# Filler matmuls on the tensor engine at the end of the projection stage and at the start of the attention stage

A Trainium2 kernel in raw Bass, reviewed for correctness before it was run.

## The reference

~~~python
import math
import jax, jax.numpy as jnp
from jax import lax
import numpy as np
D_MODEL = 1024
BATCH = 1
SEQ = 1024
DEPTH = 1
HEAD_DIM = 64
FOX_HEADS = 8
FOX_WIDTH = FOX_HEADS * HEAD_DIM
MLSTM_HEADS = 8
MLSTM_QK_DIM = 32
MLSTM_V_DIM = 64
MLSTM_QK_WIDTH = MLSTM_HEADS * MLSTM_QK_DIM
MLSTM_V_WIDTH = MLSTM_HEADS * MLSTM_V_DIM
MIX_WIDTH = FOX_WIDTH + MLSTM_V_WIDTH
CONV_WIDTH = 4
FOX_BLOCK = 128
MLSTM_CHUNK = 64
SPLIT_WIDTHS = (FOX_WIDTH, FOX_WIDTH, FOX_WIDTH, FOX_HEADS,
                MLSTM_QK_WIDTH, MLSTM_QK_WIDTH, MLSTM_V_WIDTH,
                MLSTM_HEADS, MLSTM_HEADS, MLSTM_V_WIDTH)
IN_PROJ_WIDTH = sum(SPLIT_WIDTHS)
N_EXPERTS = 32
TOP_K = 4
D_EXPERT = D_MODEL
SWIGLU_ALPHA = 1.702
SWIGLU_LIMIT = 7.0
MOE_BLOCK = 128
NORM_EPS = 1e-5
kernel_name = "hymba_fox_mlstm_moe_layer"
def rms_norm(x, w):
    xf = x.astype(jnp.float32)
    y = xf * lax.rsqrt(jnp.mean(xf * xf, axis=-1, keepdims=True) + NORM_EPS)
    return (y * w.astype(jnp.float32)).astype(x.dtype)
def to_heads(t, n_heads):
    b, s, w = t.shape
    return t.reshape(b, s, n_heads, w // n_heads).transpose(0, 2, 1, 3)
def head_group_norm(t, w):
    b, h, s, d = t.shape
    tf = t.astype(jnp.float32)
    tf = tf * lax.rsqrt(jnp.mean(tf * tf, axis=-1, keepdims=True) + NORM_EPS)
    return tf.transpose(0, 2, 1, 3).reshape(b, s, h * d) * w.astype(jnp.float32)
def causal_depthwise_conv(u, w):
    c = u.shape[-1]
    return lax.conv_general_dilated(
        u, w.astype(u.dtype)[:, None, :], window_strides=(1,),
        padding=[(CONV_WIDTH - 1, 0)], dimension_numbers=('NWC', 'WIO', 'NWC'),
        feature_group_count=c)
def forgetting_attention(q, k, v, log_f):
    seq = q.shape[2]
    cum = jnp.cumsum(log_f, axis=-1)
    scale = 1.0 / math.sqrt(HEAD_DIM)
    outs = []
    for blk in range(seq // FOX_BLOCK):
        start, end = blk * FOX_BLOCK, (blk + 1) * FOX_BLOCK
        qb = q[:, :, start:end].astype(jnp.float32)
        kb = k[:, :, :end].astype(jnp.float32)
        vb = v[:, :, :end].astype(jnp.float32)
        scores = jnp.einsum('bhqd,bhkd->bhqk', qb, kb) * scale
        scores = scores + cum[:, :, start:end, None] - cum[:, :, None, :end]
        q_pos = start + jnp.arange(FOX_BLOCK)
        mask = jnp.arange(end)[None, :] <= q_pos[:, None]
        scores = jnp.where(mask, scores, -jnp.inf)
        probs = jax.nn.softmax(scores, axis=-1)
        outs.append(jnp.einsum('bhqk,bhkd->bhqd', probs, vb))
    return jnp.concatenate(outs, axis=2)
def mlstm_chunkwise(q, k, v, i_pre, log_f):
    b, h, seq, dk = q.shape
    dv = v.shape[-1]
    nc = seq // MLSTM_CHUNK
    k = k * (1.0 / math.sqrt(dk))
    def chunks(t):
        return jnp.moveaxis(t.reshape(t.shape[:2] + (nc, MLSTM_CHUNK) + t.shape[3:]), 2, 0)
    qs, ks, vs = (chunks(t.astype(jnp.float32)) for t in (q, k, v))
    is_, fs = chunks(i_pre), chunks(log_f)
    causal = jnp.tril(jnp.ones((MLSTM_CHUNK, MLSTM_CHUNK), dtype=bool))
    def step(carry, inp):
        c_s, n_s, m = carry
        qc, kc, vc, ic, fc = inp
        bcum = jnp.cumsum(fc, axis=-1)
        dmat = bcum[..., :, None] - bcum[..., None, :] + ic[..., None, :]
        dmat = jnp.where(causal, dmat, -jnp.inf)
        inter = bcum + m[..., None]
        m_t = jnp.maximum(inter, jnp.max(dmat, axis=-1))
        w_inter = jnp.exp(inter - m_t)
        s = jnp.einsum('bhtd,bhsd->bhts', qc, kc) * jnp.exp(dmat - m_t[..., None])
        num = (w_inter[..., None] * jnp.einsum('bhtd,bhde->bhte', qc, c_s)
               + jnp.einsum('bhts,bhse->bhte', s, vc))
        den = w_inter * jnp.einsum('bhtd,bhd->bht', qc, n_s) + jnp.sum(s, axis=-1)
        h_out = num / jnp.maximum(jnp.abs(den), jnp.exp(-m_t))[..., None]
        b_last = bcum[..., -1]
        g = b_last[..., None] - bcum + ic
        m_new = jnp.maximum(b_last + m, jnp.max(g, axis=-1))
        decay = jnp.exp(b_last + m - m_new)
        wk = jnp.exp(g - m_new[..., None])
        c_new = decay[..., None, None] * c_s + jnp.einsum('bhs,bhsd,bhse->bhde', wk, kc, vc)
        n_new = decay[..., None] * n_s + jnp.einsum('bhs,bhsd->bhd', wk, kc)
        return (c_new, n_new, m_new), h_out
    init = (jnp.zeros((b, h, dk, dv), jnp.float32), jnp.zeros((b, h, dk), jnp.float32),
            jnp.zeros((b, h), jnp.float32))
    _, hs = lax.scan(step, init, (qs, ks, vs, is_, fs))
    return jnp.moveaxis(hs, 0, 2).reshape(b, h, seq, dv)
def moe_ffn(h, router_w, router_b, w_gu, b_gu, w_down, b_down):
    bsz, seq, d = h.shape
    n_tok = bsz * seq
    hf = h.reshape(n_tok, d)
    logits = (hf @ router_w).astype(jnp.float32) + router_b.astype(jnp.float32)
    top_v, top_i = lax.top_k(logits, TOP_K)
    gates = jax.nn.softmax(top_v, axis=-1)
    n_slot = n_tok * TOP_K
    buf_len = -(-n_slot // MOE_BLOCK) * MOE_BLOCK + N_EXPERTS * MOE_BLOCK
    n_blocks = buf_len // MOE_BLOCK
    e_flat = top_i.reshape(-1)
    tok_flat = jnp.arange(n_slot, dtype=jnp.int32) // TOP_K
    order = jnp.argsort(e_flat)
    e_sorted, tok_sorted, w_sorted = e_flat[order], tok_flat[order], gates.reshape(-1)[order]
    counts = jnp.bincount(e_flat, length=N_EXPERTS)
    starts = jnp.cumsum(counts) - counts
    padded = ((counts + MOE_BLOCK - 1) // MOE_BLOCK) * MOE_BLOCK
    pad_end = jnp.cumsum(padded)
    pad_start = pad_end - padded
    pos = pad_start[e_sorted] + (jnp.arange(n_slot) - starts[e_sorted])
    buf_tok = jnp.zeros((buf_len,), jnp.int32).at[pos].set(tok_sorted)
    buf_w = jnp.zeros((buf_len,), jnp.float32).at[pos].set(w_sorted)
    block_e = jnp.minimum(
        jnp.searchsorted(pad_end, jnp.arange(n_blocks) * MOE_BLOCK, side='right'), N_EXPERTS - 1)
    def expert_block(args):
        idx, e = args
        xb = hf[idx]
        gu = xb @ w_gu[e] + b_gu[e]
        gate = jnp.minimum(gu[:, :D_EXPERT], SWIGLU_LIMIT)
        up = jnp.clip(gu[:, D_EXPERT:], -SWIGLU_LIMIT, SWIGLU_LIMIT)
        act = (up + 1.0) * (gate * jax.nn.sigmoid(SWIGLU_ALPHA * gate))
        return act @ w_down[e] + b_down[e]
    y = lax.map(expert_block, (buf_tok.reshape(n_blocks, MOE_BLOCK), block_e))
    y = y.reshape(buf_len, d).astype(jnp.float32) * buf_w[:, None]
    out = jnp.zeros((n_tok, d), jnp.float32).at[buf_tok].add(y)
    return out.reshape(bsz, seq, d).astype(h.dtype)
def setup_inputs(seed: int = 0) -> dict:
    key = jax.random.key(seed)
    ks = jax.random.split(key, 20)
    n = jax.random.normal
    L = DEPTH
    return {
        "x": n(ks[0], (BATCH, SEQ, D_MODEL), jnp.float32),
        "attn_norm_w": 1.0 + 0.02 * n(ks[1], (L, D_MODEL), jnp.float32),
        "w_in": n(ks[2], (L, D_MODEL, IN_PROJ_WIDTH), jnp.float32) * D_MODEL ** -0.5,
        "fox_f_bias": 3.0 + 0.5 * n(ks[3], (L, FOX_HEADS), jnp.float32),
        "fox_q_norm_w": 1.0 + 0.02 * n(ks[4], (L, HEAD_DIM), jnp.float32),
        "fox_k_norm_w": 1.0 + 0.02 * n(ks[5], (L, HEAD_DIM), jnp.float32),
        "fox_out_norm_w": 1.0 + 0.02 * n(ks[6], (L, FOX_WIDTH), jnp.float32),
        "mlstm_conv_w": 0.5 * n(ks[7], (L, CONV_WIDTH, 2 * MLSTM_QK_WIDTH), jnp.float32),
        "mlstm_i_bias": 0.1 * n(ks[8], (L, MLSTM_HEADS), jnp.float32),
        "mlstm_f_bias": 3.0 + 0.5 * n(ks[9], (L, MLSTM_HEADS), jnp.float32),
        "mlstm_out_norm_w": 1.0 + 0.02 * n(ks[10], (L, MLSTM_V_WIDTH), jnp.float32),
        "w_out": n(ks[11], (L, MIX_WIDTH, D_MODEL), jnp.float32) * MIX_WIDTH ** -0.5,
        "moe_norm_w": 1.0 + 0.02 * n(ks[12], (L, D_MODEL), jnp.float32),
        "router_w": n(ks[13], (L, D_MODEL, N_EXPERTS), jnp.float32) * D_MODEL ** -0.5,
        "router_b": 0.01 * n(ks[14], (L, N_EXPERTS), jnp.float32),
        "expert_w_gate_up": n(ks[15], (L, N_EXPERTS, D_MODEL, 2 * D_EXPERT), jnp.float32) * D_MODEL ** -0.5,
        "expert_b_gate_up": 0.01 * n(ks[16], (L, N_EXPERTS, 2 * D_EXPERT), jnp.float32),
        "expert_w_down": n(ks[17], (L, N_EXPERTS, D_EXPERT, D_MODEL), jnp.float32) * D_EXPERT ** -0.5,
        "expert_b_down": 0.01 * n(ks[18], (L, N_EXPERTS, D_MODEL), jnp.float32),
    }
def reference(x, attn_norm_w, w_in, fox_f_bias, fox_q_norm_w, fox_k_norm_w, fox_out_norm_w,
              mlstm_conv_w, mlstm_i_bias, mlstm_f_bias, mlstm_out_norm_w, w_out, moe_norm_w,
              router_w, router_b, expert_w_gate_up, expert_b_gate_up, expert_w_down,
              expert_b_down):
    split_at = [int(s) for s in np.cumsum(SPLIT_WIDTHS)[:-1]]
    for layer in range(DEPTH):
        h = rms_norm(x, attn_norm_w[layer])
        proj = h @ w_in[layer]
        (fq, fk, fv, ff, mq, mk, mv, mi, mf, mo) = jnp.split(proj, split_at, axis=-1)
        fq = rms_norm(to_heads(fq, FOX_HEADS), fox_q_norm_w[layer])
        fk = rms_norm(to_heads(fk, FOX_HEADS), fox_k_norm_w[layer])
        fv = to_heads(fv, FOX_HEADS)
        fox_log_f = jax.nn.log_sigmoid(
            (ff + fox_f_bias[layer]).astype(jnp.float32)).transpose(0, 2, 1)
        fox_y = head_group_norm(forgetting_attention(fq, fk, fv, fox_log_f),
                                fox_out_norm_w[layer])
        qk = jax.nn.silu(causal_depthwise_conv(jnp.concatenate([mq, mk], axis=-1),
                                               mlstm_conv_w[layer]))
        mq, mk = qk[..., :MLSTM_QK_WIDTH], qk[..., MLSTM_QK_WIDTH:]
        m_i = (mi + mlstm_i_bias[layer]).astype(jnp.float32).transpose(0, 2, 1)
        m_log_f = jax.nn.log_sigmoid(
            (mf + mlstm_f_bias[layer]).astype(jnp.float32)).transpose(0, 2, 1)
        m_h = mlstm_chunkwise(to_heads(mq, MLSTM_HEADS), to_heads(mk, MLSTM_HEADS),
                              to_heads(mv, MLSTM_HEADS), m_i, m_log_f)
        mlstm_y = head_group_norm(m_h, mlstm_out_norm_w[layer]) * jax.nn.sigmoid(
            mo.astype(jnp.float32))
        mixed = jnp.concatenate([fox_y, mlstm_y], axis=-1).astype(x.dtype)
        x = x + mixed @ w_out[layer]
        h2 = rms_norm(x, moe_norm_w[layer])
        x = x + moe_ffn(h2, router_w[layer], router_b[layer], expert_w_gate_up[layer],
                        expert_b_gate_up[layer], expert_w_down[layer], expert_b_down[layer])
    return x
_drawn_inputs = setup_inputs
def setup_inputs(seed=0):
    import zlib
    import numpy as np
    out = dict(_drawn_inputs(seed))
    spreads = {}
    factors = {'mlstm_i_bias': 8.0, 'expert_b_gate_up': 8.0, 'expert_b_down': 8.0}
    for name, (base, spread) in spreads.items():
        noise = np.random.default_rng([zlib.crc32(name.encode()), seed]).standard_normal(out[name].shape)
        drawn = base * np.exp(spread * noise) if base else spread * noise
        out[name] = __import__('jax').numpy.asarray(drawn.astype(out[name].dtype))
    for name, factor in factors.items():
        out[name] = (out[name] * factor).astype(out[name].dtype)
    return out
~~~

## The kernel before

This version passed the check below.

Parts that the change does not touch are left out, as marked.

~~~python
import math
import concourse.bass as bass
from concourse import mybir
P = 128
D = 1024
S = 1024
TT = S // P
KT = D // P
H = 8
HD = 64
QK = 32
AUG = HD + 2
SC = 2 * HD
VA = HD + 1
NE = 32
TOPK = 4
CH = 512
W_IN = 3096
EPS = 1e-5
ALPHA = 1.702
LIMIT = 7.0
NEG = -1e30
UN = 64
NW = 3 * UN
SBMAX = S * TOPK // UN + NE
SLOTS = (SBMAX + 2) * UN
SSB = S * TOPK // NW + NE
NCH = 6
GU = 4
HC = CH // 2
C_FQ, C_FK, C_FV, C_FF, C_MQ, C_MV, C_MI, C_MF, C_MO = 0, 512, 1024, 1536, 1544, 2056, 2568, 2576, 2584
def layer_kernel(nc, A, out):
    f32, f32r, i32, u32 = mybir.dt.float32, mybir.dt.float32r, mybir.dt.int32, mybir.dt.uint32
    ALU, ACT, AX = mybir.AluOpType, mybir.ActivationFunctionType, mybir.AxisListType
    X = AX.X
    base = (nc.sbuf_base + 63) // 64 * 64
    KB = 1024
    A_X = base
    A_W = A_X + 64 * KB
    A_RAW = A_W + 64 * KB
    A_E = A_RAW + 48 * KB
# ... lines 42 to 53 left out
    XH = rx.take("XH", [P, KT, S], f32r)
    XL = rx.take("XL", [P, KT, S], f32r)
    r1w = Region(A_W, 48 * KB)
    WH1 = r1w.take("WH1", [P, KT, CH], f32r)
    RW = r1w.take("RW", [P, KT, CH])
    WL1 = r1w.take("WL1", [P, KT, CH], f32r)
    QRAW = Region(A_W + 16 * KB, 12 * KB).take("QRAW", [P, 3, H, 2, HD])
    KRAW = [Region(A_W + 28 * KB, 4 * KB).take("KRAW0", [P, H, 2, HD])]
    rw = Region(A_W, 64 * KB)
    WH = rw.take("WH", [P, 2, KT, CH], f32r)
    WL = rw.take("WL", [P, 2, KT, CH], f32r)
    RAW = Region(A_RAW, 48 * KB).take("RAW", [P, 3, KT, CH])
# ... lines 66 to 68 left out
    A_CONST = ext.at
# ... lines 70 to 77 left out
    A_TR = ext.at
    TR = ext.take("TR", [P, TT, P])
# ... lines 80 to 86 left out
    MY = Region(A_RAW, 16 * KB).take("MY", [P, TT, CH])
    r1a = Region(A_W + 48 * KB, 16 * KB)
    CV = r1a.take("CV", [P, 2, S])
    SG = r1a.take("SG", [P, 2, S])
    r2a = Region(A_W + 48 * KB, 16 * KB)
    KTOK = r2a.take("KTOK", [P, 2, 2 * P])
    QZ = r2a.take("QZ", [P, H, P])
    WT = r2a.take("WT", [P, H, P])
    PT = r2a.take("PT", [P, H, P])
# ... lines 96 to 99 left out
    U = Region(A_RAW + 16 * KB, 17 * KB).take("U", [P, 4, S + 3])
    QKT = U[:, :, 3:S + 3]
    r1c = Region(A_RAW + 32 * KB, 16 * KB)
    wb1 = r1c.take("wb1", [P, D])
    GH = r1c.take("GH", [P, KT, P], f32r)
    GL = r1c.take("GL", [P, KT, P], f32r)
    R = r1c.take("R", [P, S])
# ... lines 107 to 109 left out
    KA = r3x.take("KA", [P, H, S], f32r)
    KB_ = r3x.take("KB", [P, H, S], f32r)
    CROW, MROW, STK = HD, HD + 2, HD + 2 + 2 * H
    EARLY = 5
    r2d = Region(A_RAW + 32 * KB + 64, 12 * KB - 64)
    MBC = r2d.take("MBC", [P, 2, H, P])
# ... lines 116 to 121 left out
    SR = 3
# ... lines 123 to 128 left out
    VAU = r1.take("VAU", [P, 2, H, VA])
    MOS = r1.take("MOS", [P, 2, CH])
    CST = r1.take("CST", [P, 2, 4 * VA])
# ... lines 132 to 137 left out
    MB = r1.take("MB", [P, TT + 1, H])
    bank_pairs = [nc.alloc_psum_tensor(f"banks{2 * i}_{2 * i + 1}", [P, 2 * CH], f32) for i in range(4)]
# ... lines 140 to 142 left out
    def dram(name, shape, dt=f32):
        return nc.dram_tensor(name, shape, dt, kind="Internal").ap()
# ... lines 145 to 155 left out
    def sem(name):
        held.append(nc.alloc_semaphore(name))
# ... lines 158 to 178 left out
    def inv_root(pool, link, o, sums, n):
        link(pool.tensor_scalar(o, sums, 1.0 / n, EPS, ALU.mult, ALU.add))
        return pool.tensor_tensor(o, o, half[:, 0:o.shape[1]], ALU.pow)
    def transposes_of(pe, t, src, s_free, s_done):
        if t >= 2:
            pe.wait_ge(s_free, t - 1)
        for g in range(2):
            b = ps[2 * (t % 2) + g]
# ... lines 187 to 200 left out
    KINDS = ("mv", "qk", "mo", "q", "k", "v")
    COLS = (C_MV, C_MQ, C_MO, C_FQ, C_FK, C_FV)
    LATE = [(n, j) for n in range(2, len(KINDS)) for j in range(TT)]
    NL = len(LATE)
# ... lines 205 to 209 left out
    OUTS = [("mv", j) for j in range(TT)] + [("g", 0), ("g", 1)] + [("qk", j) for j in range(TT)]
# ... lines 211 to 214 left out
    OUT_OF = {x: i for i, x in enumerate(OUTS)}
    READER = {"kt": "act", "g": "dve", "q": "dve", "k": "dve", "v": "act", "mv": "act", "qk": "act", "mo": "act"}
    RING = 4
    FREED = []
    for i, (kind, _) in enumerate(OUTS):
        FREED.append((READER[kind], len([x for x in OUTS[:i + 1] if READER[x[0]] == READER[kind]])))
    STAGED = [x for x in OUTS if x[0] not in ("g", "qk", "kt")]
    STAGE_OF = {x: i for i, x in enumerate(STAGED)}
    NORMED = {x: i for i, x in enumerate(x for x in OUTS if x[0] in ("q", "k"))}
# ... lines 224 to 227 left out
    AFTER = range(2 * NL, STEP0 + (TT + 1) * SLOTS_A_STEP)
    def stage12():
# ... lines 230 to 236 left out
        s_out = sem("s1_out")
        s_free = {"dve": sem("s1_freed_dve"), "act": sem("s1_freed_act")}
        s_sq, s_ssq, s_rsq = sem("s1_sq"), sem("s1_ssq"), sem("s1_rsq")
        s_hq, s_lq, s_hsent, s_cn, s_dC = (sem("s1_" + n) for n in ("hq", "lq", "hsent", "cneg", "dC"))
# ... lines 241 to 259 left out
        def stored(eng, x):
            i = STAGE_OF[x]
            eng.wait_ge(s_sent[i % SR], 16 * len([y for y in STAGED[i % SR:i + 1:SR] if y not in NORMED]))
        with nc.Block() as block:
            @block.sync
            def _(sp):
# ... lines 266 to 268 left out
                def store(x):
                    kind, j = x
                    i = STAGE_OF[x]
                    if kind in ("q", "k"):
                        sp.wait_ge(s_lq, NORMED[x] + 1)
                        sp.dma_start((dQ if kind == "q" else dK)[tok(j), :], parts[:].bitcast(f32).rearrange("p h a d -> p (h a d)")).then_inc(s_hsent, 16)
                        return
                    sp.wait_ge(s_free["act"], FREED[OUT_OF[x]][1])
                    to = {"v": dV, "mv": dMV, "mo": dMO}[kind]
                    sp.dma_start(to[tok(j), :], stage[:, i % SR].rearrange("p h c -> p (h c)")).then_inc(s_sent[i % SR], 16)
# ... lines 279 to 317 left out
                def raw_keys(t):
                    if t == 1:
                        sp.wait_ge(s_hsent, 16 * len(NORMED))
                    if t >= 2:
                        sp.wait_ge(s_out, OUT_OF["kt", (t - 2, 1)] + 1)
                    sp.dma_start(KRAW[t % 2][:].rearrange("p h a d -> p (h a d)"), dK[tok(t), :]).then_inc(s_kraw[t % 2], 16)
                def raw_rows(j):
                    if j == 0:
                        sp.wait_ge(s_w, 4 * len(KINDS))
                        sp.wait_ge(s_hsent, 16 * (TT + 1))
                        raw_keys(0)
# ... lines 329 to 334 left out
                    if 3 <= j < EARLY + 3:
                        t = j - 3
                        sp.wait_ge(s_free["act"], FREED[OUT_OF["kt", (t, 1)]][1])
                        sp.dma_start(KA[0:HD, :, tok(t)].bitcast(f32), KB_[0:HD, :, tok(t)].bitcast(f32)).then_inc(s_kaug, 16)
                    if j == 4:
                        sp.wait_ge(s_out, OUT_OF["v", 3] + 1)
                        sp.dma_start(KA[CROW:CROW + 2, :, 0:CH].bitcast(f32), dC[:, :, 0:CH]).then_inc(s_kaug, 16)
                sp.dma_start(xin[:, 0], x2[tok(0), :]).then_inc(s_x[0], 16)
                sp.dma_start(wb1[:], A["attn_norm_w"][0].partition_broadcast(P)).then_inc(s_wb, 16)
# ... lines 344 to 355 left out
                for j in range(4):
                    sp.dma_start(cw[:, j], A["mlstm_conv_w"][0, j].rearrange("(c p) -> p c", p=P), allow_slow_non_contiguous=True).then_inc(s_cw, 16)
                for j in range(TT):
                    if j == 1:
# ... lines 360 to 364 left out
                for u in range(NL):
                    n, j = LATE[u]
                    if j == 1 and n + 1 < len(KINDS):
                        sp.wait_ge(s_w, 4 * (n + 1))
                        weights(n + 1)
# ... lines 370 to 381 left out
                for i in range(SR):
                    sp.wait_ge(s_sent[i], 16 * len([y for y in STAGED[i::SR] if y not in NORMED]))
            @block.gpsimd
            def _(pool):
# ... lines 386 to 420 left out
                def root(x):
                    i = NORMED[x]
                    pool.wait_ge(s_ssq, i + 1)
                    if i >= 2:
                        pool.wait_ge(s_free["dve"], 2 + i - 1)
                    inv_root(pool, link, rsq[:, i % 2], ssq[:, i % 2], HD).then_inc(s_rsq, 1)
                def scale(x):
                    pool.wait_ge(s_free["dve"], FREED[OUT_OF[x]][1])
                    v = stage[:, STAGE_OF[x] % SR]
                    w = bc(qkw[:, NORMED[x] // TT, :].unsqueeze(1), [P, H, HD])
# ... lines 431 to 476 left out
            def _(act):
                link = chain(act, "s1_act")
                def split_hi(n, q):
                    act.wait_ge(s_raw[q], 16 * (n + 1))
                    if n >= 1:
                        if q < 3:
                            act.wait_ge(s_wused, 3 * (n - 1) + q + 1)
                        else:
                            act.wait_ge(s_out, OUT_OF[KINDS[n - 1], TT - 1] + 1)
                    act.activation(WH1[:, 2 * q:2 * q + 2], RW[:, 2 * q:2 * q + 2], ACT.Copy).then_inc(s_whi, 1)
                def squares_in(t):
                    act.wait_ge(s_x[t], 16)
# ... lines 489 to 491 left out
                def evict(x, fn):
# ... lines 493 to 495 left out
                    staged_wait(act, i)
                    act.activation(stage[:, i % SR].rearrange("p h c -> p (h c)"), ps[4 + o % RING][:], fn).then_inc(s_free["act"], 1)
                def sigmoid(c):
                    act.wait_ge(s_cv, c + 1)
# ... lines 500 to 538 left out
                for t in range(TT):
                    squares_in(t)
                    if t >= 1:
                        hi_of(act, t - 1, s_tp, s_hi, XH)
                        if t <= 4:
                            split_hi(0, t - 1)
                hi_of(act, TT - 1, s_tp, s_hi, XH)
                act.wait_ge(s_gw, 96)
                act.activation(GH[:], graw[:], ACT.Copy).then_inc(s_ghi, 1)
                for j in range(TT):
# ... lines 549 to 551 left out
                    evict(("mv", j), ACT.Copy)
                act.wait_ge(s_free["dve"], 2)
                link(act.activation(lf[:], zg[:], ACT.Abs))
                link(act.activation(lf[:], lf[:], ACT.Exp, scale=-1.0))
                act.activation(lf[:], lf[:], ACT.Ln, bias=onec[:, 0:1]).then_inc(s_ln, 1)
                for j in range(TT):
# ... lines 558 to 562 left out
                    if j == 0:
                        act.wait_ge(s_uz, 1)
                    act.activation(U[:, j // 2, 3 + (j % 2) * CH:3 + (j % 2 + 1) * CH], ps[4 + o % RING][:], ACT.Copy).then_inc(s_free["act"], 1)
                    if j in (4, 6):
                        sigmoid((j - 4) // 2)
# ... lines 568 to 583 left out
                def keys_out(t):
                    for g in range(2):
                        o = OUT_OF["kt", (t, g)]
                        act.wait_ge(s_out, o + 1)
                        act.activation(KB_[:, 4 * g:4 * g + 4, tok(t)], ps[4 + o % RING][:].rearrange("p (h c) -> p h c", h=4), ACT.Copy).then_inc(s_free["act"], 1)
                for u in range(NL):
                    n, j = LATE[u]
                    kind = KINDS[n]
                    for hf in range(2):
                        piece(*slot(2 * u + hf))
                        before_last = late(u - 2) if u >= 2 else None
                        if hf == 1 and before_last in NORMED:
                            rounded(before_last)
                        if j == TT - 1 and n + 1 < len(KINDS):
                            split_hi(n + 1, 2 * hf)
                            split_hi(n + 1, 2 * hf + 1)
                    if kind in ("q", "k"):
# ... lines 601 to 603 left out
                        if i >= 1:
                            act.wait_ge(s_ssq, i)
                        act.activation(sq[:], ps[4 + o % RING][:], ACT.Square).then_inc(s_sq, 1)
                    else:
                        if early_keys(u) is not None:
# ... lines 609 to 613 left out
            def _(dve):
                link = chain(dve, "s1_dve")
                def split_lo(n, q):
                    dve.wait_ge(s_whi, 4 * n + q + 1)
                    ks = slice(2 * q, 2 * q + 2)
                    dve.tensor_tensor(WL1[:, ks], RW[:, ks], WH1[:, ks].bitcast(f32), ALU.subtract).then_inc(s_w, 1)
                def conv(c):
                    dve.wait_ge(s_u_freed, FREED[OUT_OF["qk", 2 * c + 1]][1])
                    v = CV[:, c % 2]
                    link(dve.tensor_scalar(v, U[:, c, 3:S + 3], cw[:, 3, c:c + 1], None, ALU.mult))
# ... lines 624 to 699 left out
                def normed(x):
                    i, o = NORMED[x], OUT_OF[x]
                    staged_wait(dve, STAGE_OF[x])
                    dve.wait_ge(s_rsq, i + 1)
                    dve.tensor_tensor(stage[:, STAGE_OF[x] % SR], ps[4 + o % RING][:].rearrange("p (h c) -> p h c", h=H),
                                      bc(rsq[:, i % 2].unsqueeze(2), [P, H, HD]), ALU.mult).then_inc(s_free["dve"], 1)
                def rest(x):
                    dve.wait_ge(s_hq, NORMED[x] + 1)
                    hi = 0 if x[0] == "k" else 1
                    dve.tensor_tensor(parts[:, :, 1 - hi], stage[:, STAGE_OF[x] % SR], parts[:, :, hi].bitcast(f32), ALU.subtract).then_inc(s_lq, 1)
                s_u_freed = s_free["act"]
                dve.wait_ge(s_wb, 16)
                for t in range(TT):
# ... lines 713 to 715 left out
                    if t >= 1:
                        lo_of(dve, t - 1, s_hi, s_hT, XH, XL)
                        if t <= 4:
                            split_lo(0, t - 1)
                lo_of(dve, TT - 1, s_hi, s_hT, XH, XL)
                dve.wait_ge(s_ghi, 1)
                dve.tensor_tensor(GL[:], graw[:], GH[:].bitcast(f32), ALU.subtract).then_inc(s_g, 1)
                for q in range(4):
                    split_lo(1, q)
                for g in range(2):
                    o = OUT_OF["g", g]
                    dve.wait_ge(s_out, o + 1)
                    dve.tensor_scalar(zg[:, g * CH:(g + 1) * CH], ps[4 + o % RING][:], gb[:, 0:1], None, ALU.add).then_inc(s_free["dve"], 1)
                dve.wait_ge(s_ln, 1)
                link(dve.scalar_tensor_tensor(out=lf[:], in0=zg[:], scalar=0.0, in1=lf[:], op0=ALU.min, op1=ALU.subtract))
# ... lines 731 to 761 left out
                for u in range(NL):
                    n, j = LATE[u]
                    x, last = (KINDS[n], j), late(u - 1) if u >= 1 else None
                    for hf in range(2):
                        piece(*slot(2 * u + hf))
                        if hf == 0 and last in NORMED:
                            normed(last)
                        if j == TT - 1 and n + 1 < len(KINDS):
                            split_lo(n + 1, 2 * hf)
                            split_lo(n + 1, 2 * hf + 1)
# ... lines 772 to 779 left out
            def _(pe):
                def group(x, between=None):
                    kind, j = x
                    o = OUT_OF[x]
                    n = KINDS.index(kind)
                    if o >= RING:
                        e, c = FREED[o - RING]
                        pe.wait_ge(s_free[e], c)
                    b = ps[4 + o % RING]
                    for k in range(KT):
                        if between is not None and k % 4 == 0:
# ... lines 791 to 793 left out
                        if kind == "qk":
                            c, cols = tok(j // 2), slice((j % 2) * CH, (j % 2 + 1) * CH)
                            last = mm3(pe, b[:], WH1[:, k, c], WL1[:, k, c], XH[:, k, cols], XL[:, k, cols], k == 0, k == KT - 1)
                        else:
                            last = mm3(pe, b[:], XH[:, k, tok(j)], XL[:, k, tok(j)], WH1[:, k], WL1[:, k], k == 0, k == KT - 1)
                        if j == TT - 1 and k in (1, 3, 5):
                            last.then_inc(s_wused, 1)
# ... lines 801 to 815 left out
                def from_state(t):
                    pe.wait_ge(s_ktok, t + 1)
                    for g in range(2):
                        last = pe.matmul(ps[2 + g][:, 0:4 * VA], QKT[:, g, tok(t)], CST[:, g], start=True, stop=True)
                    last.then_inc(s_int, 1)
                def scores(t):
# ... lines 822 to 824 left out
                    for g in range(2):
                        last = pe.matmul(ps[g][:], QKT[:, 2 + g, tok(t)], QZ[:, 4 * g:4 * g + 4].rearrange("p h c -> p (h c)"), start=True, stop=True)
                    last.then_inc(s_S, 1)
                def from_chunk(t):
# ... lines 829 to 831 left out
                    for h in range(H):
                        last = pe.matmul(ps[2 + h // 4][:, (h % 4) * VA:(h % 4 + 1) * VA], PT[:, h], VAU[:, t % 2, h], start=True, stop=True)
                    last.then_inc(s_intra, 1)
                def update(t):
                    pe.wait_ge(s_kw, t + 1)
                    pe.wait_ge(s_num, t + 1)
                    for g in range(2):
                        last = pe.matmul(ps[2 + g][:, 0:4 * VA], kw[:, g * P:(g + 1) * P], VAU[:, t % 2, 4 * g:4 * g + 4].rearrange("p h c -> p (h c)"), start=True, stop=True)
                    last.then_inc(s_upd, 1)
                def piece(t, s):
                    if t is None:
# ... lines 843 to 848 left out
                        if s == -3:
                            pe.wait_ge(s_e, 2)
                            pe.matmul(ps[2][:, 0:TT * H], last_row[:], TR[:, :, 64:64 + H], start=True, stop=True).then_inc(s_mb, 1)
                    elif t < TT:
                        if s == 1:
                            keys(t)
                        if s == 2:
                            from_state(t)
                            scores(t)
                        if s == 4:
                            from_chunk(t)
                        if s == 5:
                            update(t)
                pe.wait_ge(s_c, 2)
                for t in range(4):
                    turned(t)
                for j in range(TT):
                    pe.wait_ge(s_hT, j + 1)
                    group(("mv", j))
                    if j + 4 < TT:
                        turned(j + 4)
                pe.wait_ge(s_g, 1)
                for g in range(2):
                    o = OUT_OF["g", g]
                    e, c = FREED[o - RING]
                    pe.wait_ge(s_free[e], c)
                    cols = slice(g * CH, (g + 1) * CH)
                    for k in range(KT):
                        last = mm3(pe, ps[4 + o % RING][:], GH[:, k], GL[:, k], XH[:, k, cols], XL[:, k, cols], k == 0, k == KT - 1)
                    last.then_inc(s_out, 1)
                for j in range(TT):
                    group(("qk", j))
                def turn_keys(t):
                    pe.wait_ge(s_kraw[t % 2], 16 * (t // 2 + 1))
                    for g in range(2):
                        o = OUT_OF["kt", (t, g)]
                        e, c = FREED[o - RING]
                        pe.wait_ge(s_free[e], c)
                        for i in range(4):
                            last = pe.transpose(ps[4 + o % RING][:, i * P:(i + 1) * P], KRAW[t % 2][:, 4 * g + i].rearrange("p a d -> p (a d)"), ident[:])
                        last.then_inc(s_out, 1)
                def inside(u, hf):
                    piece(*slot(2 * u + hf))
                    if hf == 1 and early_keys(u) is not None:
                        turn_keys(early_keys(u))
                for u in range(NL):
                    group(late(u), lambda hf: inside(u, hf))
    QA = r3x.take("QA", [P, 2, H, CH], f32r)
    QB = r3x.take("QB", [P, 2, H, CH], f32r)
    MIX = Region(A_RAW + 16 * KB, 16 * KB).take("MIX", [P, TT, CH])
    r3r = Region(A_RAW + 32 * KB, 16 * KB)
    qks = [r3r.take("qks0", [P, 2, H, 2, HD]), Region(A_RAW + 24 * KB, 8 * KB).take("qks1", [P, 2, H, 2, HD])]
    OE = r3r.take("OE", [P, 2, CH])
    r3t = Region(A_TR, 4 * KB)
    fw = r3t.take("fw", [P, CH])
    sq4 = r3t.take("sq4", [P, 2, 4, HD])
    r3e = Region(E0, left - (E0 - A_E))
    VT = r3e.take("VT", [P, TT, H, VA])
    hots = Region(r3e.at, 4 * KB).take("hots", [P, H, P])
    PR = r3e.take("PR", [P, 2, CH])
    identR = r3e.take("identR", [P, P], f32r)
    causR = r3e.take("causR", [P, P], f32r)
    causTR = r3e.take("causTR", [P, P], f32r)
    mcol = r3e.take("mcol", [P, 2, STK], f32r)
    nmax = r3e.take("nmax", [P, 2, H])
    rl = r3e.take("rl", [P, 2, 4])
    fsum = r3e.take("fsum", [P, 2, 4])
    zeros = r3e.take("zeros", [P, 2 * P])
    GROUPS = [(t, h, n) for t, n in ((0, 8), (1, 4), (2, 2), (3, 2)) for h in range(0, H, n)]
    def group_view(g):
        t, h, n = GROUPS[g]
        per = n // 2
        w = bank_pairs[g % 3].rearrange("p (b c) -> p b c", b=2)[:, :, 0:per * (t + 1) * P]
        return w.rearrange("p b (h c) -> p (b h) c", h=per) if t < 2 else w
    HALF = H // 2
    def later_maximum(m):
        return 4 + m // HALF, 4 + m // HALF % 4, HALF * (m // (4 * HALF)) + m % HALF
    UNITS = [(s, h, j) for s in range(2) for h in range(H) for j in range(4 * s + 4)]
    UNIT_OF = {x: u for u, x in enumerate(UNITS)}
    NU = len(UNITS)
    LASTS = {UNIT_OF[s, h, 4 * s + 3]: s * H + h for s in range(2) for h in range(H)}
    NHEAD = 2 * H
    def split_after(u):
        q, r = divmod(u - UNIT_OF[1, 5, 2], 6)
        return q if r == 0 and 0 <= q < 4 else None
    def maxima_after(u):
        if u < 28:
            return range(4 * u // 7, 4 * (u + 1) // 7)
        return range(16 + (u - 28) // 2, 17 + (u - 28) // 2) if u < 60 and u % 2 == 0 else range(0)
    def prepared_after(u):
        k = u // 7
        return (5 + k, u % 7 // 2) if u < 21 and u % 7 % 2 == 0 else None
    def rows_after(u):
# ... lines 942 to 944 left out
    TURNS = [("prep", t, i) for t in range(2) for i in (2, 3)]
# ... lines 946 to 959 left out
    TURN_OF = {x: n for n, x in enumerate(TURNS)}
    BY_ACT = {x: n for n, x in enumerate(x for x in TURNS if x[0] != "out")}
    s_wr = [[nc.alloc_semaphore(f"s4_raw{c}{q}") for q in range(4)] for c in range(2)]
# ... lines 963 to 973 left out
    WRAW = [r4x.take("WRAW0", [P, KT, CH])]
    XT = r4x.take("XT", [P, 2, 2, KT, P], f32r)
# ... lines 976 to 992 left out
    NUM = SBMAX + 4
# ... lines 994 to 1027 left out
    G = Region(A_CONST + 2 * P * 4, KB).take("G", [P, TT, NE])
    MAGIC = 12582912.0
# ... lines 1030 to 1033 left out
    VH = r6.take("VH", [P, 3, KT, CH], f32r)
    A2 = r6.take("A2", [P, KT, 2 * NW], f32r)
    T2 = r6.take("T2", [P, KT, 2 * NW], f32r)
    VL = r6.take("VL", [P, 3, KT, CH], f32r)
# ... lines 1038 to 1056 left out
    HK = KT // 2
    TOP = ALPHA * LIMIT / (1.0 + math.exp(-ALPHA * LIMIT))
    s_raw = [[nc.alloc_semaphore(f"s6_raw{i}{hf}") for hf in range(2)] for i in range(3)]
    s_hi, s_w = nc.alloc_semaphore("s6_hi"), nc.alloc_semaphore("s6_w")
    s_ic, s_xg = nc.alloc_semaphore("s6_ic"), [nc.alloc_semaphore(f"s6_xg{h}") for h in range(2)]
# ... lines 1062 to 1091 left out
    HI, LO = (slice(0, P), slice(P, NW)), (slice(NW + UN, 2 * NW), slice(NW, NW + UN))
    token_bank = (pair(3, KT * P), ps[4])
    s_blocks = nc.alloc_semaphore("s6_blocks")
    s_xT, s_xhi, s_x = (nc.alloc_semaphore("s6_" + n) for n in ("xT", "xhi", "x"))
# ... lines 1096 to 1112 left out
    def stage3():
# ... lines 1114 to 1136 left out
        HT = TT // 2
        s_wlo0 = s4("w0")
        s_ic0 = s5("first_rows")
        def on_sync(sp):
# ... lines 1141 to 1150 left out
            tile(4)
            sp.dma_start(KA[CROW:CROW + 2, :, CH:S].bitcast(f32), dC[:, :, CH:S]).then_inc(s_aug, 16)
            sp.wait_ge(s_hots, 1)
            for h in range(H):
                sp.dma_start(KA[MROW:STK, h].bitcast(f32).rearrange("p (r c) -> p r c", c=P), bc(hots[MROW:STK, h].unsqueeze(1), [2 * H, TT, P])).then_inc(s_aug, 16)
            for t in range(TT):
                if t >= 4:
# ... lines 1158 to 1175 left out
            sp.dma_start(rw[:], A["router_w"][0].rearrange("(k p) e -> p k e", p=P)).then_inc(s_rw, 16)
            sp.dma_start(wbT[:], A["moe_norm_w"][0].rearrange("(k p) -> p k", p=P), allow_slow_non_contiguous=True).then_inc(s_rw, 16)
            sp.dma_start(rb[:], A["router_b"][0].partition_broadcast(P)).then_inc(s_rw, 16)
            for t in range(TT + 1):
# ... lines 1180 to 1203 left out
        def on_gpsimd(pool):
# ... lines 1205 to 1215 left out
            def keys(t, g):
                pool.wait_ge(s_ta, BY_ACT["prep", t, g] + 1)
                pool.tensor_copy(KA[0:HD, 4 * g:4 * g + 4, tok(t)], KB_[0:HD, 4 * g:4 * g + 4, tok(t)]).then_inc(s_ka, 1)
            def head(n):
                return MIX[:, 4 * (n // H):4 * (n // H) + 4, (n % H) * HD:(n % H + 1) * HD]
# ... lines 1221 to 1251 left out
            pool.wait_ge(s_T, TURN_OF["out", NHEAD - 1] + 1)
            pool.iota(iotaE[:], pattern=[[1, NE]], base=0, channel_multiplier=0, allow_small_or_imprecise_dtypes=True)
            pool.iota(iotaR[:], pattern=[[1, UN]], base=0, channel_multiplier=0, allow_small_or_imprecise_dtypes=True)
            pool.iota(iotaU[:], pattern=[[1, NUM]], base=0, channel_multiplier=0, allow_small_or_imprecise_dtypes=True)
            pool.iota(srow[:], pattern=[[1, 1]], base=0, channel_multiplier=1, allow_small_or_imprecise_dtypes=True)
            pool.iota(tokid[:], pattern=[[P, TT]], base=0, channel_multiplier=1, allow_small_or_imprecise_dtypes=True).then_inc(s_it, 1)
            pool.tensor_copy(onesR[:], ones[:])
            pool.tensor_copy(beforeR[:], before[:]).then_inc(s_on, 1)
# ... lines 1260 to 1410 left out
        def on_vector(dve):
# ... lines 1412 to 1416 left out
            def biggest_of_group(g):
                t, h, n = GROUPS[g]
                dve.wait_ge(s_mx, g + 1)
                if t >= 2 and h == 0:
                    dve.wait_ge(s_mcol, t - 1)
                dve.tensor_reduce(nmax[:, t % 2, h:h + n], group_view(g), X, ALU.max, negate=True).then_inc(s_nmax, 1)
                if h + n == H:
                    dve.wait_ge(s_nmax, g + 1)
                    columns_of(t, slice(0, H))
            def biggest(m):
                r, t, h = later_maximum(m)
                dve.wait_ge(s_mx, len(GROUPS) + m + 1)
                if m % HALF == 0:
                    dve.wait_ge(s_mcol, r - 1)
                dve.tensor_reduce(nmax[:, r % 2, h:h + 1], pair(0, (t + 1) * P), X, ALU.max, negate=True).then_inc(s_nmax, 1)
                if m % HALF == HALF - 1:
                    dve.wait_ge(s_nmax, len(GROUPS) + m + 1)
                    columns_of(r, slice(h + 1 - HALF, h + 1))
            def columns_of(r, heads):
# ... lines 1436 to 1456 left out
            link(dve.memset(mcol[:, :, CROW:CROW + 2].bitcast(f32), 1.0))
            for g in range(len(GROUPS)):
                biggest_of_group(g)
            for i in (2, 3):
# ... lines 1461 to 1599 left out
        def on_tensor(pe):
# ... lines 1601 to 1617 left out
            def maxima_of_group(g):
# ... lines 1619 to 1624 left out
                for b in range(2):
                    o = ps[2 * (g % 3) + b]
                    ends = o[:, 0:per * w].rearrange("p (h c) -> p h c", h=per)[:, :, t * P:w]
                    pe.matmul(ends, identR[:], bc(causR[:].unsqueeze(1), [P, per, P]), start=True, stop=False)
                    for i in range(per):
                        head = h + b * per + i
                        if head % 4 == 0:
                            pe.wait_ge(s_first, 2 * t + head // 4 + 1)
                        for at, to in (((0, t * P), (t * P, w)) if t else ((0, w),)):
                            last = pe.matmul(o[:, i * w + at:i * w + to], QA[0:MROW, 0, head, tok(t)], KA[0:MROW, head, at:to], start=False, stop=i == per - 1 and to == w)
                last.then_inc(s_mx, 1)
            def maximum(m):
                r, t, h = later_maximum(m)
                pe.wait_ge(s_nmax, len(GROUPS) + m)
                if t == 4 and h == 0:
                    pe.wait_ge(s_one, 5)
# ... lines 1641 to 1645 left out
                for g in range(2):
                    n = min((t + 1) * P - g * CH, CH)
                    o = ps[g]
                    pe.matmul(o[:, 0:n], q, KA[0:MROW, h, g * CH:g * CH + n], start=True, stop=g == 0)
                pe.matmul(o[:, n - P:n], identR[:], causR[:], start=False, stop=True).then_inc(s_mx, 1)
            def rows(r):
                n = TURN_OF["rows", r]
                pe.wait_ge(s_mcol, r + 1)
                free_turn(n)
                pe.transpose(ps[6 + n % 2][0:STK, 0:P], mcol[:, r % 2].bitcast(f32), ident[:]).then_inc(s_T, 1)
            def scores(u):
                s, h, j = UNITS[u]
                c0 = P * max(0, j - 4 * s)
                n = CH - c0
                if u >= 2:
                    pe.wait_ge(s_P, u - 1)
                if h == 0 and j == 0:
                    pe.wait_ge(s_ta, BY_ACT["rows", 4 * s + 3] + 1)
                if s == 1 and h == HALF and j == 0:
                    pe.wait_ge(s_ta, BY_ACT["rows", 11] + 1)
                if u == 0:
                    pe.wait_ge(s_aug, 16 * (1 + H))
                    pe.wait_ge(s_const, 2)
                o = ps[2 + u % 2][:, 0:n]
                pe.matmul(o, KA[0:STK, h, tok(j)], QA[0:STK, s, h, c0:CH], start=True, stop=False)
                last = pe.matmul(o, KB_[:, h, tok(j)], QB[:, s, h, c0:CH], start=False, stop=j < 4 * s)
                if j >= 4 * s:
                    last = pe.matmul(o[:, 0:P], identR[:], causTR[:], start=False, stop=True)
                last.then_inc(s_S, 1)
            def values(u):
                s, h, j = UNITS[u]
                c0 = P * max(0, j - 4 * s)
                n = s * H + h
                if h == 0:
                    pe.wait_ge(s_vt, j + 1)
                if j == 0 and n >= 2:
                    pe.wait_ge(s_oe, n - 1)
                pe.wait_ge(s_P, u + 1)
                pe.matmul(ps[4 + n % 2][0:VA, c0:CH], VT[:, j, h], PR[:, u % 2, 0:CH - c0], start=j == 0, stop=j == 4 * s + 3).then_inc(s_pv, 1)
            def turn_out(n):
                k = TURN_OF["out", n]
                pe.wait_ge(s_oe, n + 1)
                free_turn(k)
                for t in range(4):
                    last = pe.transpose(ps[6 + k % 2][:, t * VA:(t + 1) * VA], OE[0:VA, n % 2, tok(t)], ident[0:VA, 0:VA])
                last.then_inc(s_T, 1)
            for t in range(2):
                for i in (2, 3):
                    prepare(t, i)
            pe.wait_ge(s_const, 1)
            pe.wait_ge(s_one, 1)
            for t in range(4):
                for g, of in enumerate(GROUPS):
                    if of[0] == t:
                        maxima_of_group(g)
                if t + 2 <= 4:
                    for i in (2, 3):
                        prepare(t + 2, i)
                if t >= 1:
                    rows(t - 1)
            rows(3)
            scores(0)
            for u in range(NU):
                if u + 1 < NU:
                    scores(u + 1)
                for m in maxima_after(u):
                    maximum(m)
                if prepared_after(u):
                    prepare(*prepared_after(u))
                if rows_after(u) is not None:
                    rows(rows_after(u))
                if turned_after(u) is not None:
                    turn_out(turned_after(u))
                values(u)
            def mixed(t):
                if t == 0:
                    pe.wait_ge(s_mix, H)
                if t >= 2:
                    pe.wait_ge(s_mlo, t)
                if t == HT:
                    pe.wait_ge(s_mix, NHEAD)
                if t == 1:
                    pe.wait_ge(s_o, NHEAD)
                for k in range(KT):
                    src = MIX[:, t, k * P:(k + 1) * P] if k < 4 else MY[:, t, (k - 4) * P:(k - 3) * P]
                    last = pe.transpose((ps[2 + k // 4] if t == 0 else ps[6 + k // 4])[:, (k % 4) * P:(k % 4 + 1) * P], src, ident[:])
                last.then_inc(s_M, 1)
            def project(t, c):
                for k in range(KT):
                    if t == 0 and c == 1 and k % 2 == 0:
                        pe.wait_ge(s_wlo, k // 2 + 1)
                    last = mm3(pe, ps[2 * (t % 2) + c], XT[:, t % 2, 0, k], XT[:, t % 2, 1, k], WH[:, c, k], WL[:, c, k], k == 0, k == KT - 1)
                last.then_inc(s_pr, 1)
            def later_tiles(t):
                pe.wait_ge(s_sel, t + 1)
# ... lines 1741 to 1790 left out
            later_tiles(TT - 1)
            pe.matmul(ps[6][:, (TT - 1) * NE:TT * NE], beforeR[:], selS[:, TT - 1], start=False, stop=True).then_inc(s_rank, 1)
            for t in range(TT):
                pe.wait_ge(s_tok_r, t + 1)
# ... lines 1795 to 1798 left out
            pe.wait_ge(s_diag, 1)
            pe.matmul(ps[2][:, 0:SSB + 1], ones[:], diag[:], start=True, stop=True).then_inc(s_exp, 1)
            pe.wait_ge(s_tab, 1)
            for j in range(3):
                last = pe.matmul(ps[3][0:1, j * UN:j * UN + SSB + 1], entf[:, j:j + 1], ident[:, 0:SSB + 1], start=True, stop=True)
            last.then_inc(s_tb, 1)
            pe.wait_ge(s_ix, 4)
# ... lines 1806 to 1809 left out
    YR = 4
# ... lines 1811 to 1814 left out
    GT = r7.take("GT", [P, S], f32r)
# ... lines 1816 to 1818 left out
    def stage6():
# ... lines 1820 to 1836 left out
        HI_ALL, LEFT = slice(0, NW), slice(P, 2 * P)
# ... lines 1838 to 2152 left out
        def on_tensor(pe):
# ... lines 2154 to 2169 left out
            def bias_in(o, c):
                return pe.matmul(o, hot_e[:, c // 2], btab[:, (c % 2) * CH:(c % 2 + 1) * CH], start=True, stop=False)
            def turned(s, a):
                pe.wait_ge(s_a, s * G2 + (2 + (a + 1) * 4))
# ... lines 2174 to 2251 left out
            for t in range(TT):
                if t >= 3:
                    pe.wait_ge(s_xb, t - 2)
                for j in range(2):
                    pe.matmul(ps[2 * (t % 3) + j], GT[0:3 * NE, tok(t)], bd3[0:3 * NE, j * CH:(j + 1) * CH], start=True, stop=False)
                pe.wait_ge(s_gd, t + 1)
                pe.wait_ge(s_picked[t % YR][0], 16 * (t // YR + 1))
                for j in range(2):
                    last = pe.matmul(ps[2 * (t % 3) + j], gdiag[:, t], yk[:, t % YR, 0, j * CH:(j + 1) * CH], start=False, stop=True)
                last.then_inc(s_yb, 1)
        return on_sync, on_gpsimd, on_scalar, on_vector, on_tensor
# ... lines 2263 to 2288 left out
_INS = ["x", "attn_norm_w", "w_in", "fox_f_bias", "fox_q_norm_w", "fox_k_norm_w", "fox_out_norm_w", "mlstm_conv_w",
        "mlstm_i_bias", "mlstm_f_bias", "mlstm_out_norm_w", "w_out", "moe_norm_w", "router_w", "router_b",
        "expert_w_gate_up", "expert_b_gate_up", "expert_w_down", "expert_b_down"]
def kernel(**inputs):
# ... lines 2293 to 2298 left out
    for name in _INS:
        a = _np.ascontiguousarray(inputs[name])
        arrays[f"in_{name}"] = a
        args[name] = nc.dram_tensor(f"in_{name}", a.shape, _mybir.dt.from_np(a.dtype), kind="ExternalInput").ap()
    out = nc.dram_tensor("out_0", (1, S, D), _mybir.dt.float32, kind="ExternalOutput").ap()
# ... lines 2304 to 2307 left out
~~~

## The change

The change keeps the PE array's clock warm over the seam between stage 1/2 and stage 3, where the tensor engine would otherwise idle while queries are prepared and constants arrive. Six matmuls on resident operands go into the next bank of the output ring once its reader has freed it. Eight more go into bank 5 after the first query transposes. None of the results is read: each bank's next real group starts with `start=True`, so the numbers should not change.

~~~diff
--- before.py
+++ after.py
@@ -892,8 +892,12 @@
                     if hf == 1 and early_keys(u) is not None:
                         turn_keys(early_keys(u))
                 for u in range(NL):
                     group(late(u), lambda hf: inside(u, hf))
+                e, c = FREED[len(OUTS) - RING]
+                pe.wait_ge(s_free[e], c)
+                for i in range(6):
+                    pe.matmul(ps[4 + len(OUTS) % RING][:], XH[:, 0, tok(0)], WH1[:, 0], start=True, stop=True)
     QA = r3x.take("QA", [P, 2, H, CH], f32r)
     QB = r3x.take("QB", [P, 2, H, CH], f32r)
     MIX = Region(A_RAW + 16 * KB, 16 * KB).take("MIX", [P, TT, CH])
     r3r = Region(A_RAW + 32 * KB, 16 * KB)
@@ -1691,8 +1695,10 @@
                 last.then_inc(s_T, 1)
             for t in range(2):
                 for i in (2, 3):
                     prepare(t, i)
+            for i in range(8):
+                pe.matmul(ps[5], KA[0:HD, 0, tok(0)], KA[0:HD, 0, 0:CH], start=True, stop=True)
             pe.wait_ge(s_const, 1)
             pe.wait_ge(s_one, 1)
             for t in range(4):
                 for g, of in enumerate(GROUPS):
~~~

## The check

The check is the build for the chip, then a run in the instruction-level simulator with its race detector on. The run must end, and the outputs must be finite and agree with the reference within bounds. The ways it can end:

A. it passes
B. a data race: two accesses to the same memory (SBUF, PSUM or DRAM) that nothing orders, a PSUM bank conflict among them
C. a semaphore race: a wait that different increments can meet, or an increment or clear that is not ordered with a wait and can change what the wait sees
D. deadlock or hang: instructions wait on each other for ever, whether the build finds the cycle, the simulator stops, or the run times out
E. NaN or inf turns up in an output or on the way
F. wrong values: finite, but they differ from the reference by more than the check allows
G. a read of memory that was never written or still holds another tile's data, or an access out of bounds
H. the build refuses the kernel: no space, an operand or instruction that the hardware rules do not allow, or a check of the builder such as low-precision accumulation
I. the chip stops the program with an error

## The review, before the run

**Stage 3 filler, output.** `ps[5]` is next used by group 2 (`GROUPS[2]` is t=1, h=4, bank pair 2, i.e. banks 4 and 5), also on PE and later in program order. Its first matmul has `start=True`. By the Trainium skill's PSUM page, that clears the written-bits of the whole bank in the quadrants written. The later `start=False` pieces therefore overwrite the filler where they are first to write. DVE reads that bank only after `s_mx`. The `prepare` turns appear to use banks 6 and 7. Safe.

**Stage 3 filler, operands.** `KA[0:HD, 0, 0:CH]` is tokens 0..3. These are early keys (`EARLY = 5`), written in stage 1/2. In stage 3, `keys(t, g)` is needed only for t = 5..7. SP writes rows 64 and up (`KA[CROW:CROW + 2, :, CH:S]`, `KA[MROW:STK, h]`). No overlap, provided the stage 1/2 DMAs are collected before the block ends. K=64, M=128, N=512 in f32r is legal.

**Stage 1/2 filler, output.** `OUTS` holds 8 mv, 2 g, 8 qk, 32 late and, it appears, 10 kt entries: 60 in all. `ps[4 + 60 % 4]` is bank 4, last used by output 56. `FREED[len(OUTS) - RING]` is exactly output 56's reader and count. The bank is free, and no increment is added or lost. No deadlock: that eviction does not depend on the filler.

**Stage 1/2 filler, `WH1[:, 0]`.** The last split is for "v", and group v already waited for it. `QRAW` starts at `A_W + 16 * KB` and `KRAW0` at `A_W + 28 * KB`, both past the 16 KB of `WH1`. `QA` and `WH` reuse those bytes only in later stages, across the block end.

**Stage 1/2 filler, `XH[:, 0, tok(0)]`.** This is the place that deserves the least trust. `r3x` yields `KA`, `KB_`, `QA` and `QB`, 32 KB each, so 128 KB. That fits only over `A_X` plus `A_W` (64 + 64 KB), because `A_RAW` holds live `MY` and `U`. So `KA` lies on `XH` byte for byte, `[P, 8, S]` on `[P, 8, S]`, and `KB_` lies on `XL`.

The existing code shows the overlay. The copy of the `CROW` rows into columns 0:CH is preceded by `sp.wait_ge(s_out, OUT_OF["v", 3] + 1)`, so that the v groups have finished with tokens 0..3.

Within this same block, SP issues two writes over the bytes the filler reads:
- `sp.dma_start(KA[0:HD, :, tok(t)]..., KB_[0:HD, :, tok(t)]...)` with t = 0 at j = 3, which covers `XH[0:64, 0, 0:128]`.
- `sp.dma_start(KA[CROW:CROW + 2, :, 0:CH]..., dC[:, :, 0:CH])` at j = 4, which covers `XH[64:66, 0, 0:512]`.

Both signal only `s_kaug`. The filler comes after group ("v", 7) and reads all 128 partitions of `XH[:, 0, 0:128]`. Its only new wait is on `s_free[e]`, an eviction count. No PE line shown waits on `s_kaug`.

PE does wait on `s_kraw` for later DMAs of the same SP queue. The Trainium skill's DMA page says that completion is not FIFO per issuing engine, so this may not order them. Before the change, the last read of `XH[:, :, tok(0)]` was group ("v", 0), and the kt and `s_out` chain ordered these DMAs after it. The filler adds a read after that hand-over, perhaps with no edge to either write.

In time, the t = 0 copy has probably landed by then, and the filler's result is dropped, so outputs would stay right. If the `s_kraw` waits do not order them, a detector that goes by ordering still sees a DMA write and a PE read of the same SBUF bytes with nothing between them.

**Numerics.** Old and new bytes are finite rounded values, and the products are discarded. No NaN or wrong value is expected.

**What could save it.** An `s_kaug` wait in the unseen lines that feeds back to PE, or a detector that orders one queue's DMAs.

A 0.17, B 0.75, C 0.01, D 0.01, E 0.01, F 0.01, G 0.02, H 0.01, I 0.01

Forecast: B

## The result

The version read memory that it had not written, or went out of bounds.

~~~text
RuntimeError: Attempt to read data for sbuf tensor XH_49 (id: 6) accessed memory that's potentially conflicting with
  - KA_91 (line 49, 
~~~

## The repair

A later version passed the same check. Against the failing version:

~~~diff
--- before.py
+++ after.py
@@ -890,19 +890,19 @@
                 def inside(u, hf):
                     piece(*slot(2 * u + hf))
                     if hf == 1 and early_keys(u) is not None:
                         turn_keys(early_keys(u))
                 for u in range(NL):
                     group(late(u), lambda hf: inside(u, hf))
                 e, c = FREED[len(OUTS) - RING]
                 pe.wait_ge(s_free[e], c)
                 for i in range(6):
-                    pe.matmul(ps[4 + len(OUTS) % RING][:], XH[:, 0, tok(0)], WH1[:, 0], start=True, stop=True)
+                    pe.matmul(ps[4 + len(OUTS) % RING][:], XH[:, 0, tok(TT - 1)], WH1[:, 0], start=True, stop=True)
     QA = r3x.take("QA", [P, 2, H, CH], f32r)
     QB = r3x.take("QB", [P, 2, H, CH], f32r)
     MIX = Region(A_RAW + 16 * KB, 16 * KB).take("MIX", [P, TT, CH])
     r3r = Region(A_RAW + 32 * KB, 16 * KB)
     qks = [r3r.take("qks0", [P, 2, H, 2, HD]), Region(A_RAW + 24 * KB, 8 * KB).take("qks1", [P, 2, H, 2, HD])]
     OE = r3r.take("OE", [P, 2, CH])
     r3t = Region(A_TR, 4 * KB)
     fw = r3t.take("fw", [P, CH])
     sq4 = r3t.take("sq4", [P, 2, 4, HD])
~~~

## Why

The fault is the operand `XH[:, 0, tok(0)]` in the filler at the end of stage 1/2. At that point in the program some of those bytes no longer belong to `XH`.

`XH` is `[P, KT, S]` and `KA` is `[P, H, S]`. With KT = H = 8, S = 1024 and 4-byte elements, each takes 32 KB per partition. The lines that place their regions are left out, but the message says that a read of `XH` met `KA`, so the two share bytes. If they start at the same address, `KA[:, 0, c]` is `XH[:, 0, c]`.

`KA` is already filled inside stage 1/2. Under `if 3 <= j < EARLY + 3`, with t = j - 3, SP issues `sp.dma_start(KA[0:HD, :, tok(t)].bitcast(f32), KB_[0:HD, :, tok(t)].bitcast(f32))`. With `EARLY = 5`, t runs over 0..4, which is columns 0..639. At j = 4 it writes `KA[CROW:CROW + 2, :, 0:CH]`, which is rows 64 and 65, columns 0..511.

The copy for t = 0 covers rows 0..63 of columns 0..127. The filler reads all 128 partitions of exactly those columns. So 66 of the 128 partitions it reads are taken over by these two writes.

In PE's code order the transposes for `("kt", (0, 1))` come inside the late groups. ACT evicts them, SP waits for that eviction, and then SP copies t = 0 into `KA`. The filler comes after every late group and after one more eviction wait. By then, going by the message, `KA` held bytes there, and the simulator refused a read made through `XH`.

No wait added in front of the filler would help. Had the filler waited for `s_kaug`, it would still have read `KA`'s bytes under the name `XH`.

The repair changes one operand, `tok(0)` to `tok(TT - 1)`, which is columns 896..1023. The stage 1/2 writes into `KA` shown above stop at column 639. Token tiles 5 to 7 of the keys are written in stage 3, where `keys(t, g)` on the GpSimd engine copies into `KA[0:HD, ...]`. The bytes read are therefore still `XH`'s own. This is a cure, because nothing shown in the block writes them after `XH` was filled. It also removes the read of the bytes that the two DMAs write.

The rest of the change stands unaltered in the version that passed, so none of it fails by itself. That covers the wait on `FREED[len(OUTS) - RING]`, the destination bank, the operand `WH1[:, 0]`, and all eight stage 3 matmuls that read `KA`.

The message is cut off. It does not say which of the two writes into `KA` the checker met, nor which of the six matmuls stopped the run. The message printed reports no data race.

## On a chip

By the code shown, wrong outputs are not expected: the filler would multiply finite activation, key or gate values, and nothing shown reads its product in that bank. The next use shown of that bank, in the second `GROUPS` size of stage 3, begins with `start=True`, which by the Trainium skill's PSUM page clears the written-bits so that the new group overwrites the old data. The failing version was not run on a chip.

## The review in hindsight

The review found the cause: the operand `XH[:, 0, tok(0)]`, the overlay of `KA` on `XH`, and both SP writes into it. It chose B and gave G only 0.02.

The step that went wrong is the conclusion drawn after "In time, the t = 0 copy has probably landed by then, and the filler's result is dropped, so outputs would stay right." That sentence, not wrong in itself, describes a read through `XH` of bytes that `KA` has since taken, which is the read the simulator refuses. The review noted the hand-over but weighed the order alone, and did not conclude that the old name would no longer own the bytes at that moment.

The same slip shows in "What could save it. An `s_kaug` wait". Such a wait would order the two accesses and leave the read just as stale. The guard `sp.wait_ge(s_out, OUT_OF["v", 3] + 1)`, which the review itself quoted, marks a hand-over of those columns from `XH` to `KA`. A read of them through `XH` placed after the last group is on the wrong side of it, whatever PE waits for first.

## What to carry to other kernels

When a filler or warm-up instruction is added late in a stage, check whether its operand's bytes have already been handed to another tensor that overlays them, column range by column range. Ask two separate questions: is the read ordered against the new owner's write, and does the old name still own the bytes when the read runs? A wait can answer the first and leave the second failing. A result that is thrown away does not excuse the read; look for an operand whose part of the buffer is not yet reused, and check that the next writer of that part is ordered after the read.
